# A change to a kernel

A Trainium2 kernel in raw Bass. Each change is traced through the code before it is run; then its result is given, and at the end why.

## The inputs

From the reference program:

~~~python
D_MODEL = 1024
BATCH = 1
SEQ = 256
DEPTH = 2
GRID_W = 64
CTX_LEN = 256
HEAD_DIM = 64
ATTN_SCALE = HEAD_DIM ** -0.5
BLOCK = 128
N_MIX_HEADS = D_MODEL // HEAD_DIM
A_HEADS = N_MIX_HEADS // 2
A_KV_HEADS = A_HEADS // 4
A_WINDOW = 128
B_HEADS = N_MIX_HEADS - A_HEADS
NA_KH_MAX = 8
NA_KW = 16
NA_QCOLS = 16
NA_KCOLS = 32
C_HEADS = D_MODEL // (2 * HEAD_DIM)
C_VDIM = 2 * HEAD_DIM
ROPE_THETA = 10000.0
ROPE_AXIS_DIM = HEAD_DIM // 2
FF_DIM = 256 * math.ceil(8 * D_MODEL / (3 * 256))
N_EXPERTS = 8
TOP_K = 2
EXPERT_FF = 7 * D_MODEL // 2
LN_EPS = 1e-5
N_EVEN = (DEPTH + 1) // 2
N_ODD = DEPTH // 2
DN_ALPHA = (2 * DEPTH) ** 0.25
DN_BETA = (8 * DEPTH) ** -0.25
MASK_VALUE = -1e30
A_Q = A_HEADS * HEAD_DIM
A_KV = A_KV_HEADS * HEAD_DIM
B_W = B_HEADS * HEAD_DIM
AB_SPLITS = [A_Q, A_Q + A_KV, A_Q + 2 * A_KV, A_Q + 2 * A_KV + B_W, A_Q + 2 * A_KV + 2 * B_W]
AB_IN = A_Q + 2 * A_KV + 3 * B_W
AB_OUT = A_Q + B_W
C_QK = C_HEADS * 2 * HEAD_DIM
~~~

The reference program's inputs, by name, type and shape:

~~~text
x: float32 [1, 256, 1024]
c: float32 [1, 1024]
ctx: float32 [1, 256, 1024]
c_ctx: float32 [1024]
w_mod: float32 [2, 1024, 6144]
b_mod: float32 [2, 6144]
ln_g: float32 [2, 2, 1024]
ln_b: float32 [2, 2, 1024]
w_in_ab: float32 [1, 1024, 2304]
w_out_ab: float32 [1, 1024, 1024]
sink_a: float32 [1, 8]
rpb_b: float32 [1, 8, 15, 31]
w_in_c: float32 [1, 1024, 3072]
w_out_c: float32 [1, 1024, 1024]
lam_c: float32 [1, 4, 64]
subln_c: float32 [1, 128]
w_ffn_up: float32 [1, 1024, 5632]
w_ffn_down: float32 [1, 2816, 1024]
w_router: float32 [1, 1024, 8]
w_exp_up: float32 [1, 8, 1024, 7168]
w_exp_down: float32 [1, 8, 3584, 1024]
~~~

## The kernel

This version passes the check below. Parts that the changes do not touch are left out, as marked.

~~~python
import math
from contextlib import ExitStack
import numpy as np
import concourse.bass as bass
from concourse import mybir
F32 = mybir.dt.float32
F32R = mybir.dt.float32r
U32 = mybir.dt.uint32
I32 = mybir.dt.int32
ALU = mybir.AluOpType
ACT = mybir.ActivationFunctionType
AX = mybir.AxisListType
P = 128
# ... lines 14 to 16 left out
CTX = 256
BLK = 4
TOK = BLK * P
# ... lines 20 to 44 left out
MOD_PRE, MOD_ATT, MOD_DOWN = 4, 13, (5, 2)
# ... lines 46 to 51 left out
C_ID, C_ROT, C_MA, C_MB, C_COS, C_SIN, C_IOTA, C_ADD = 0, 128, 256, 768, 832, 1088, 1344, 1352
# ... lines 53 to 116 left out
def trunk(nc, x, ctx_in, vecs, consts, item_consts, w_mod, ln_g, ln_b, w_in_ab, w_out_ab, sink_a, rpb, w_in_c,
          w_out_c, lam_c, subln, w_up, w_down, w_router, w_eup, w_edown, out):
    ctx = ExitStack()
    with ctx:
        base = 16512
        def sb(name, shape, dt, off):
            return nc.alloc_sbuf_tensor_at(name, shape, dt, offset=base + off)
        def sem(name):
            return ctx.enter_context(nc.semaphore(name))
        K = 1024
        X = sb("X", [P, BLK, D], F32, 0)
        HH = sb("HH", [P, KT, TOK], F32R, 16 * K)
        HL = sb("HL", [P, KT, TOK], F32R, 32 * K)
        ROWS_AT = sb("ROWS_AT", [P, KT, TOK], F32, 32 * K)
        RAW = sb("RAW", [P, RING, CW], F32, 48 * K)
        WH = sb("WH", [P, 2, CW], F32R, 80 * K)
        WL = sb("WL", [P, 2, CW], F32R, 96 * K)
        CN = sb("CN", [P, C_ALL], F32, 112 * K)
        o = 112 * K + 5440
        assert 4 * C_ALL <= 5440
        ZERO = sb("ZERO", [P, 512], F32, o); o += 2048
        VT = sb("VT", [P, 160], F32, o); o += 640
        ST = sb("ST", [P, KT, LANE], F32, o); o += 1024
        MODC = sb("MODC", [P, DEPTH, 48, 2], F32, o); o += 768
        SINK = sb("SINK", [P, A_HEADS], F32, o); o += 32
        LAMP = sb("LAMP", [P, 4 * HD], F32, o); o += 1024
        SUBC = sb("SUBC", [P, 1], F32, o); o += 32
        SM = sb("SM", [P, 384], F32, o); o += 1536
        IDX = sb("IDX", [P, 2, 8], U32, o); o += 64
        R0 = 125 * K
        assert o <= R0, o
        F = sb("F", [P, KT, TOK], F32, R0)
        ROWS_PRE = sb("ROWS_PRE", [P, 2, 512], F32, R0 + 58 * K)
        RAWF = sb("RAWF", [P, 2, CW], F32, R0 + 16 * K)
        QT = sb("QT", [P, 8, TOK], F32, R0)
        KTT = sb("KTT", [P, 8, TOK], F32, R0 + 16 * K)
        V0 = sb("V0", [P, BLK, 640], F32, R0 + 32 * K)
        BIAS = sb("BIAS", [P, 2, B_HEADS, SEQ], F32, R0 + 42 * K)
# ... lines 155 to 160 stand in the diff
        OSBX = sb("OSBX", [P, D], F32, R0 + 52 * K)
        VR = sb("VR", [112, P], F32, R0 + 62 * K)
        VRN = sb("VRN", [48, P], F32, R0 + 62 * K + 512)
        ZP = sb("ZP", [B_HEADS * DR, ZL + 1], F32, R0 + 64 * K)
        GT = sb("GT", [P, FT, TOK], F32, R0)
        GH = sb("GH", [P, 2, 4, TOK], F32R, R0 + 44 * K)
        GL = sb("GL", [P, 2, 4, TOK], F32R, 16 * K)
        T = sb("T", [P, 2, 512], F32, R0 + 60 * K)
        GATE = sb("GATE", [P, 2, D], F32, R0 + 64 * K)
        LNR = sb("LNR", [P, 2, D], F32, R0 + 72 * K)
        TMP = sb("TMP", [P, 512], F32, R0 + 80 * K)
        WR = sb("WR", [P, KT, LANE], F32, 113 * K)
        LSUM = sb("LSUM", [P, SEQ], F32, R0 + 48 * K)
        NST = EFT // 4
        up_order = [(0, "g", 0), (0, "g", 1), (1, "g", 0), ("big", "g", 0),
                    (1, "g", 1), (2, "g", 0), (2, "g", 1), ("big", "g", 1),
                    (0, "u", 0), (0, "u", 1), (1, "u", 0), ("big", "u", 0),
                    (1, "u", 1), (2, "u", 0), (2, "u", 1), ("big", "u", 1)]
        order = [(who, what, st, kh) for st in range(NST) for who, what, kh in up_order]
        order += [(who, "d", st, 0) for st in range(NST) for who in (0, 1, "big", 2)]
        order += [(who, "d", st, 1) for st in range(NST) for who in (0, "big", 1)]
        order += [(2, "d", st, 1) for st in range(NST)]
        CPI = len(order)
        BPI = 6 * NST
        SPI = CPI - BPI
# ... lines 186 to 204 left out
        GS = sb("GS", [P, NS, EFT, LANE], F32, R0 + 40 * K)
# ... lines 206 to 223 left out
        NM = lambda g: SM[:, 24 + (g % 2) * 4:28 + (g % 2) * 4]
# ... lines 225 to 227 left out
        RI = lambda g: SM[:, 56 + (g % 2) * 4:60 + (g % 2) * 4]
# ... lines 229 to 252 left out
        PS = ctx.enter_context(nc.psum_tensor("PS", [P, 8, 512], F32))
        fbias = nc.dram_tensor("bias_rows", [B_HEADS * DR, GRID_W, ZL], F32, kind="Internal").ap()
        ident = CN[:, C_ID:C_ID + P]
        def mod_row(n):
            if n < MOD_PRE:
                return ROWS_PRE[:, n % 2, :].rearrange("p (j q) -> p j q", j=4)
            return ROWS_AT[:, n % 2 * 4:n % 2 * 4 + 4, TOK - P:TOK]
# ... lines 260 to 279 left out
        for nh, u, nk, k0 in units:
            rows = w_down[0][k0 * P:(k0 + nk) * P, nh * 512:(nh + 1) * 512]
# ... lines 282 to 300 left out
        for c in range(2, C_MOE):
            loads.append(("weight", c))
            rows_here = {C_OUT0: MOD_ATT, C_DN + DU + 2: 1, C_DN + DU + 3: 1}.get(c, int(C_DN < c <= C_DN + MOD_DOWN[0]))
# ... lines 304 to 309 left out
        def mod_block(n):
            return (0, 2, 1, 3)[n] if n < MOD_PRE else n % NB_MOD
# ... lines 312 to 340 left out
        s_modrow = sem("mod_row_copied")
# ... lines 342 to 362 left out
        s_ptp = sem("probs_transposed")
# ... lines 364 to 369 left out
        s_oth = sem("attention_hi_ready")
        s_otr = sem("attention_split")
# ... lines 372 to 431 left out
        s_sev = sem("small_sums_copied")
        s_stp = sem("small_sums_transposed")
        s_sadd = sem("small_lanes_added")
        s_ssil = sem("small_silu_done")
        s_smul = sem("small_product_ready")
        s_y = sem("expert_out_copied")
        s_gtp = sem("return_matrix_in_psum")
        s_gtc = sem("return_matrix_ready")
        s_sc2 = sem("scattered_in_psum")
        s_myd = sem("expert_out_added")
        s_dve2 = sem("vector_chain_after_experts")
        s_yg = sem("expert_out_gated")
        s_fin = sem("output_half_ready")
        s_out = sem("output_stored")
        s_lam = sem("lambda_exp_input")
        s_lame = sem("lambda_exp_done")
        s_dve = sem("vector_chain")
        groups = [[(b, g) for b in range(4) for g in range(4)], [(b, g) for b in (2, 3) for g in range(4)]]
        NG0 = len(groups[0])
        assert MOD_ATT <= NG0 - 3 and MOD_PRE + MOD_ATT + sum(MOD_DOWN) == DEPTH * NB_MOD
        g_base = [0, NG0]
        pt_base = [0, 4 * NG0]
        NPT = 4 * NG0 + 2 * len(groups[1])
        def n_keys(l, b):
# ... lines 456 to 461 stand in the diff
            return ((0, 1), (6, 7))[q][half]
        def osb1(q):
            return OSB if q == 0 else OSBX
        def ln_blocks(p):
            return (0, 1, 2, 3) if p < 2 else (2, 3)
        h_before = [0, KT, 3 * KT, 5 * KT, 6 * KT]
        ln_before = [0, 4, 8, 10, 12]
        y_read = [0, 8, 16, 20]
        y_before = [0, 8, 8, 12]
        NT0 = 4 + 1 + 4 + 4 + 4 + 4
        NT1 = 8 + 8 + 8
        def half_place(half, dt):
            return (0, 4, 1, 5)[dt // 2] + 2 * half, dt % 2 * 2 * P
        def gate_bank(p, s, half):
            return (0 if p == 1 else 4) + s * 2 + half
        def down_hi(i):
            return GH[:, i % 2, :, :]
        def down_lo(i):
            return GH[:, 0, 2:4, :] if i == 0 else GL[:, i % 2, :, :]
        def y_bank(p, nh, b):
            return ((1 - nh) if p == 1 else nh) * 4 + b
        def head_of(l, g, j):
            if l == 1:
                return 2 * g + j // 2, j % 2, 2 * g + j // 2
# ... lines 486 to 508 left out
        def projection(l):
            every, lat = slice(0, TOK), slice(CTX, TOK)
# ... lines 511 to 623 left out
        def _(gp):
# ... lines 625 to 635 left out
            gp.wait_ge(s_modused, 2 * MOD_PRE)
# ... lines 637 to 659 left out
            for b in (2, 3):
# ... lines 661 to 666 left out
                gp.tensor_tensor(xb, xb, LNR[:, 1, :], ALU.add).then_inc(s_ln, 1)
# ... lines 668 to 671 left out
        def _(pe):
# ... lines 673 to 694 left out
            def turn_tokens(dts):
                pe.wait_ge(s_x, 64)
                for dt in dts:
                    if dt >= 4:
                        pe.wait_ge(s_xt, dt - 3)
                    for b in range(4):
                        last = nc.tensor.transpose(PS[:, (4, 5, 0, 1)[dt % 4], b * P:(b + 1) * P],
                                                   X[:, b, dt * P:(dt + 1) * P], ident)
# ... lines 703 to 736 left out
            def h_phase(h):
                bs = ln_blocks(h) if h == 3 else (0, 1, 2, 3)
                pe.wait_ge(s_ln, ln_before[h])
                for dt in range(KT):
                    if dt >= 4:
                        pe.wait_ge(s_hf, h_before[h] + dt - 3)
                    for b in bs:
                        last = nc.tensor.transpose(PS[:, dt % 4, b * P:(b + 1) * P],
                                                   X[:, b, dt * P:(dt + 1) * P], ident)
                    last.then_inc(s_hps, 1)
            def h_router():
                for b in (2, 3):
                    pe.wait_ge(s_xh, ln_before[2] + b - 1)
                    for dt in range(KT):
                        last = nc.tensor.transpose(PS[:, dt // 4 * 2 + b - 2, dt % 4 * P:(dt % 4 + 1) * P],
                                                   X[:, b, dt * P:(dt + 1) * P], ident)
                        if dt % 4 == 3:
                            last.then_inc(s_hps, 1)
            def h_halves(h):
                for half in range(2):
                    for j in range(2):
# ... lines 758 to 761 left out
                        for dt in range(KT):
                            bank, at = half_place(half, dt)
                            last = nc.tensor.transpose(PS[:, bank, at + j * P:at + (j + 1) * P],
                                                       X[:, b, dt * P:(dt + 1) * P], ident)
                            if j == 1:
                                last.then_inc(s_hps, 1)
            def gates(p):
                l, seg = p // 2, 2 if p % 2 == 0 else 5
                for s, st in ((0, 1), (1, 0)) if l == 0 else ((1, 0),):
                    for half in range(2):
                        for j in range(4):
                            col = MODC[:, l, seg * 8 + half * 4 + j, st:st + 1].to_broadcast([P, P])
                            last = nc.tensor.transpose(PS[:, gate_bank(p, s, half), j * P:(j + 1) * P], col, ident)
# ... lines 775 to 778 left out
            def rope(l, i, tiles):
                for n, tt, j in rope_tiles(l, i):
# ... lines 781 to 783 left out
                    mm(PS[:, 6 + n % 2, 0:SEQ], CN[:, C_ROT:C_ROT + P], tt[:, j, CTX:TOK],
                       start=True, stop=True).then_inc(s_rps, 1)
            def project(l):
# ... lines 787 to 808 left out
                every, lat = slice(0, TOK), slice(CTX, TOK)
# ... lines 810 to 813 left out
                for kind in plan:
                    w = split_ready(c)
                    if kind == "a":
                        tile(TOK, standing(w, plain(0), every))
# ... lines 818 to 846 left out
                            if kh == 1:
                                last.then_inc(s_qps, 1)
                        if kh == 0:
                            last.then_inc(s_khalf, 1)
                        c += 1
                    t[0] += BLK
            def attention0():
                gs = groups[0]
                pe.wait_ge(s_qdr, NT0)
                pe.wait_ge(s_rope, N_ROPE0)
                def scores(gi, b, g, units):
                    nk = n_keys(0, b)
                    for j in units:
                        u = 4 * gi + j
                        if u >= 2:
                            pe.wait_ge(s_scd, u - 1)
                        qt, half, kt = head_of(0, g, j)
                        hp = slice(half * HD, half * HD + HD)
                        mm(PS[:, u % 2, 0:nk], QT[hp, qt, b * P:(b + 1) * P], KTT[hp, kt, 0:nk],
                           start=True, stop=True).then_inc(s_sc, 1)
                def turn(i, b, g, j):
                    nk = n_keys(0, b)
                    n = 4 * i + j
                    pe.wait_ge(s_nrm, n + 1)
                    if n >= 2:
# ... lines 872 to 878 stand in the diff
                    if pair == 0 and i >= 2:
                        pe.wait_ge(s_otr, i - 1)
                    pe.wait_ge(s_ptc, 4 * i + 2 * pair + 2)
                    for kt in range(nk // P):
                        for h in range(2):
                            j = 2 * pair + h
                            last = mm(PS[h * HD:(h + 1) * HD, 4 + i % 2, pair * P:(pair + 1) * P],
                                      values(0, g, j)[:, kt, :], PT0[:, j, kt * P:(kt + 1) * P],
# ... lines 887 to 909 stand in the diff
                pe.wait_ge(s_qdr, NT0 + NT1)
                pe.wait_ge(s_rope, N_ROPE)
                def scores(i):
                    gi, (b, g) = NG0 + i, groups[1][i]
                    for j in range(4):
                        if i >= 1:
                            pe.wait_ge(s_exp, 4 * (gi - 1) + j + 1)
                        qt, half, kt = head_of(1, g, j)
                        hp = slice(half * HD, half * HD + HD)
                        mm(PS[:, S1_BANKS[j], :], QT[hp, qt, b * P:(b + 1) * P], KTT[hp, kt, :],
                           start=True, stop=True).then_inc(s_sc, 1)
                def turn(i):
                    gi = NG0 + i
                    for j in range(2):
                        n = pts_before(gi) + j
                        pe.wait_ge(s_cmb, 2 * i + j + 1)
                        pe.wait_ge(s_ptc, n - 1)
                        for kt in range(4):
                            last = nc.tensor.transpose(PS[:, 2 + n % 2, kt * P:(kt + 1) * P],
                                                       S[:, gi % 2, 2 * j, kt * P:(kt + 1) * P], ident)
                        last.then_inc(s_ptp, 1)
                def weigh(i):
                    gi, (b, g) = NG0 + i, groups[1][i]
                    if i >= 2:
                        pe.wait_ge(s_osb, i - 1)
                    pe.wait_ge(s_otr, NG0)
                    for j in range(2):
                        n = pts_before(gi) + j
                        pe.wait_ge(s_ptc, n + 1)
                        for kt in range(4):
                            last = mm(PS[:, 4 + i % 2, j * P:(j + 1) * P], PT[:, n % 2, kt * P:(kt + 1) * P],
                                      values(1, g, j)[:, kt, :], start=(kt == 0), stop=(kt == 3))
                    last.then_inc(s_ops, 1)
                def turn_block(q):
                    pe.wait_ge(s_ob, q + 1)
                    pe.wait_ge(s_exp, 4 * (NG0 + NG1))
                    for half in range(2):
                        for j in range(4):
                            last = nc.tensor.transpose(PS[:, turn1_bank(q, half), j * P:(j + 1) * P],
                                                       osb1(q)[:, (half * 4 + j) * P:(half * 4 + j + 1) * P], ident)
                        last.then_inc(s_otp, 1)
                scores(0)
                scores(1)
                for i in range(NG1):
                    turn(i)
                    if i + 2 < NG1:
                        scores(i + 2)
# ... lines 957 to 960 left out
            def project_out(l):
                c = C_OUT0 if l == 0 else C_OUT1
                pe.wait_ge(s_otr, 16 if l == 0 else 20)
                pe.wait_ge(s_modc, 2 + MOD_ATT + 2 * l)
# ... lines 965 to 981 left out
            def ffn():
# ... lines 983 to 1003 left out
                for i, (nh, u, nk, k0) in enumerate(units):
                    w = split_ready(c)
                    pe.wait_ge(s_gl, i + 1)
                    if i == DU:
                        pe.wait_ge(s_gate, 8)
                        pe.wait_ge(s_modc, 3 + MOD_ATT)
                    kind = chunks[c][0]
                    for b in range(BLK):
                        tk = slice(b * P, (b + 1) * P)
                        for k in range(nk):
                            last = mm3(PS[:, y_bank(1, nh, b), :], down_hi(i)[:, k, tk], down_lo(i)[:, k, tk],
                                       kview(kind, WH[:, w, :])[:, k, :], kview(kind, WL[:, w, :])[:, k, :],
                                       u == 0 and k == 0, u == DU - 1 and k == nk - 1)
# ... lines 1017 to 1023 left out
                    if 1 <= i <= MOD_DOWN[0]:
                        n = MOD_PRE + MOD_ATT + i - 1
# ... lines 1026 to 1044 left out
            def router():
                pe.wait_ge(s_wr, 16)
                for k in (0, 4, 1, 5, 2, 6, 3, 7):
# ... lines 1048 to 1052 left out
                    last = mm(PS[lane:lane + LANE, 4, 0:SEQ], WR[:, k, :], F[:, k, CTX:TOK],
# ... lines 1054 to 1112 left out
            def experts():
# ... lines 1114 to 1122 left out
                def phases(i):
                    first = isinstance(i, int)
                    def big_up(st, what, kh):
# ... lines 1126 to 1132 left out
                        for k in range(4):
                            kt = kh * 4 + k
                            for s in range(2):
                                sl = slice(s * P, (s + 1) * P)
                                last = mm3(PS[:, 2 * (what == "u") + s, :], HE[:, kt, sl], LE[:, kt, sl],
                                           wh[:, k, :], wl[:, k, :], kt == 0, kt == KT - 1)
# ... lines 1139 to 1154 left out
                    def small_turn(n):
# ... lines 1156 to 1167 left out
                        for ht in range(4):
                            last = nc.tensor.transpose(PS[:, turn_bank(n), ht * P:(ht + 1) * P],
                                                       SST[:, n % 3, ht * P:(ht + 1) * P], ident)
                        last.then_inc(s_stp, 1)
                    def big_turn(st, s):
# ... lines 1173 to 1178 left out
                        for k in range(4):
                            last = nc.tensor.transpose(PS[:, big_turn_bank(st, s), k * P:(k + 1) * P], AF[:, s, k * P:(k + 1) * P], ident)
                        last.then_inc(s_btp, 1)
                    def back_turn(part):
# ... lines 1183 to 1185 left out
                        for m in range(4 * part, min(4 * part + 4, 10)):
                            last = nc.tensor.transpose(PS[:, 6, m % 4 * P:(m % 4 + 1) * P],
                                                       SEL[:, m % 2, m // 2 * P:(m // 2 + 1) * P], ident)
# ... lines 1189 to 1325 left out
        def _(act):
# ... lines 1327 to 1338 left out
            def mod_row_out(n, bank):
                act.wait_ge(s_modused, 2 * n + 2)
                fn(mod_row(n), PS[:, bank, :].rearrange("p (j q) -> p j q", j=4), ACT.Copy)\
                    .then_inc(s_modrow, 1)
# ... lines 1343 to 1346 left out
            def modulate_first(half):
                act.wait_ge(s_xt, KT)
                act.wait_ge(s_modc, half + 1)
                for dt in (4 * half + 2, 4 * half + 3):
                    for s, lo in ((1, 0), (0, CTX)):
                        last = fn(F[:, dt, lo:lo + 256], F[:, dt, lo:lo + 256], ACT.Identity,
                                  bias=MODC[:, 0, dt, s:s + 1], scale=MODC[:, 0, 8 + dt, s:s + 1])
                    last.then_inc(s_hf, 2)
            tokens_out(range(0, 4))
            mod_row_out(0, 6)
            tokens_out(range(4, KT))
            split(1)
            mod_row_out(1, 7)
            modulate_first(0)
            split(2)
            mod_row_out(2, 6)
            mod_row_out(3, 7)
            modulate_first(1)
            def h_phase(h):
                l, seg = h // 2, 3 * (h % 2)
                act.wait_ge(s_modc, 4 + MOD_ATT)
                for dt in range(KT):
                    act.wait_ge(s_hps, h_before[h] + dt + 1)
                    for s, lo in ((1, 0), (0, CTX)):
                        if h == 3 and s == 1:
                            continue
                        last = fn(F[:, dt, lo:lo + 256], PS[:, dt % 4, lo:lo + 256], ACT.Identity,
                                  bias=MODC[:, l, seg * 8 + dt, s:s + 1],
                                  scale=MODC[:, l, (seg + 1) * 8 + dt, s:s + 1])
                    last.then_inc(s_hf, 1)
            def h_router():
                act.wait_ge(s_modf, 1)
                act.wait_ge(s_hps, h_before[3] + 3)
                for dt in range(4):
                    fn(F[:, dt, CTX:TOK].rearrange("p (b q) -> p b q", b=2), PS[:, 0:2, dt * P:(dt + 1) * P],
                       ACT.Identity, bias=MODF[:, 0, dt:dt + 1], scale=MODF[:, 1, dt:dt + 1]).then_inc(s_hf, 1)
            def project(l):
                t = 0 if l == 0 else NT0
                for c, tiles in projection(l):
                    split(c + 2)
                    for cols, dst in tiles:
                        act.wait_ge(s_qps, t + 1)
                        if isinstance(dst, str):
                            for kv in range(A_KV):
                                for half in range(2):
                                    last = fn(KTT[half * HD:(half + 1) * HD, kv, :],
                                              PS[kv * HD:(kv + 1) * HD, tile_bank(l, t), cols], ACT.Copy)
                            last.then_inc(s_qdr, 1)
                        else:
                            fn(dst, PS[:, tile_bank(l, t), cols], ACT.Copy).then_inc(s_qdr, 1)
                        t += 1
            def attention0():
                gs = groups[0]
                def exps(gi, b, j):
# ... lines 1401 to 1407 stand in the diff
                        act.wait_ge(s_nm, gi + 1)
                        fn(SE(gi), SD(gi), ACT.Exp).then_inc(s_sink, 1)
                def block_hi(i):
                    b, g = gs[i]
                    act.wait_ge(s_ops, 2 * i + 2)
                    fn(HH[:, 2 * g:2 * g + 2, b * P:(b + 1) * P],
                       PS[:, 4 + i % 2, 0:256].rearrange("p (j q) -> p j q", j=2), ACT.Copy).then_inc(s_oth, 1)
                act.wait_ge(s_lam, 1)
                fn(LT[:, 2:4], LT[:, 0:2], ACT.Exp).then_inc(s_lame, 1)
                sinks(0, gs[0][1])
                for j in range(4):
# ... lines 1419 to 1436 stand in the diff
                    gi = NG0 + i
                    for j in range(4):
                        act.wait_ge(s_nm, NG0 + 4 * i + j + 1)
                        fn(S[:, gi % 2, j, :], PS[:, S1_BANKS[j], :], ACT.Exp, bias=NM(gi)[:, j:j + 1],
                           scale=SCALE, accum_out=SU(gi)[:, j:j + 1]).then_inc(s_exp, 1)
                def turned(i):
                    for j in range(2):
                        n = pts_before(NG0 + i) + j
                        act.wait_ge(s_ptp, n + 1)
                        fn(PT[:, n % 2, :], PS[:, 2 + n % 2, :], ACT.Copy).then_inc(s_ptc, 1)
                def squares(i):
                    q, g = i // 4, i % 4
                    act.wait_ge(s_osb, i + 1)
                    for h in range(2):
                        at = 2 * g + h
                        fn(TQ[:, :], osb1(q)[:, at * P:(at + 1) * P], ACT.Square,
                           accum_out=SS(q)[:, at:at + 1]).then_inc(s_sqa, 1)
                        act.wait_ge(s_sqa, 2 * i + h + 1)
                def root(q):
                    act.wait_ge(s_ssq, q + 1)
                    fn(SR2(q), SS(q), ACT.Sqrt).then_inc(s_ssr, 1)
                def block_hi(q):
                    b = 2 + q
                    for half in range(2):
                        act.wait_ge(s_otp, 2 * q + half + 1)
# ... lines 1462 to 1464 left out
                exps(0)
                exps(1)
                for i in range(NG1):
                    turned(i)
                    if i + 2 < NG1:
                        exps(i + 2)
# ... lines 1471 to 1490 left out
            def norm_halves(p):
# ... lines 1492 to 1494 left out
                def block(b):
# ... lines 1496 to 1498 left out
                    fn(X[:, b, :], X[:, b, :], ACT.Identity, bias=NMR[:, b:b + 1], scale=RS[:, b:b + 1])\
                        .then_inc(s_xh, 1)
                def modulate(half, dts):
                    for dt in dts:
                        act.wait_ge(s_hps, h_before[h] + half * KT + dt // 2 * 2 + 2)
                        bank, at = half_place(half, dt)
                        fn(F[:, dt, half * CTX:(half + 1) * CTX], PS[:, bank, at:at + CTX], ACT.Identity,
                           bias=MODC[:, l, seg * 8 + dt, 1 - half:2 - half],
# ... lines 1507 to 1514 left out
            def norm_router():
                for i, b in enumerate(ln_blocks(2)):
# ... lines 1517 to 1519 left out
                    fn(X[:, b, :], X[:, b, :], ACT.Identity, bias=NMR[:, b:b + 1], scale=RS[:, b:b + 1])\
# ... lines 1521 to 1536 left out
            def product_hi(i):
                nh, u, nk, k0 = units[i]
                if i >= 2:
                    act.wait_ge(*used[C_DN + i - 2])
                act.wait_ge(s_mul, min(k0 + nk, FT))
                fn(down_hi(i)[:, 0:nk, :], GT[:, k0:k0 + nk, :], ACT.Copy).then_inc(s_gh, 1)
# ... lines 1543 to 1556 left out
            for i in range(len(units)):
                if i == 0:
                    gates(1)
                if 1 <= i <= MOD_DOWN[0]:
                    mod_row_out(MOD_PRE + MOD_ATT + i - 1, i % 2)
                if DU + 2 <= i < DU + 2 + MOD_DOWN[1]:
                    n = DEPTH * NB_MOD - MOD_DOWN[1] + i - DU - 2
                    mod_row_out(n, 4 + n % 2)
# ... lines 1565 to 1574 left out
            fn(EXD, DIF, ACT.Exp).then_inc(s_ge, 1)
            gates(3)
            act.wait_ge(*used[C_MOE - 1])
            def gathered(i, dt):
# ... lines 1579 to 1581 left out
                fn(FE[:, dt, :], ps[:, 0:BIG], ACT.Identity, bias=shift, scale=scale)
                fn(FS[:, dt, :], ps[:, BIG:SLOTS], ACT.Identity, bias=shift, scale=scale).then_inc(s_gev, 1)
# ... lines 1584 to 1596 left out
            for dt in range(KT):
                act.wait_ge(s_gsm, dt // 4 + 1)
                last = fn(FS[:, dt, :], PS[:, 7 if dt < 4 else 6, dt % 4 * NS * LANE:(dt % 4 + 1) * NS * LANE],
                          ACT.Identity, bias=MODC[:, 1, 24 + dt, 0:1], scale=MODC[:, 1, 32 + dt, 0:1])
# ... lines 1601 to 1604 left out
            for kh in range(2):
                for dt in (4 * kh, 4 * kh + 1):
                    act.wait_ge(s_gat, 4 * kh + 2)
                    fn(FE[:, dt, :], PS[:, dt // 2, dt % 2 * BIG:(dt % 2 + 1) * BIG], ACT.Identity,
                       bias=MODC[:, 1, 24 + dt, 0:1], scale=MODC[:, 1, 32 + dt, 0:1]).then_inc(s_gev, 2)
# ... lines 1610 to 1712 left out
        def _(dve):
# ... lines 1714 to 1732 left out
            for l in range(DEPTH):
                for seg in (1, 4):
                    at = VT[:, l * 48 + seg * 8:l * 48 + seg * 8 + 8]
                    link(v.tensor_scalar(at, at, 1.0, None, ALU.add))
            mod_batches = [0]
            def mod_columns(n0, n1, bank):
# ... lines 1739 to 1743 left out
                v.tensor_tensor(MODC[:, l, nb:ne, :], ps, VT[:, l * 48 + nb:l * 48 + ne].unsqueeze(2)
                                .to_broadcast([P, ne - nb, 2]), ALU.add).then_inc(s_modc, 1)
            def first_columns(half, bank):
# ... lines 1747 to 1749 left out
                v.tensor_tensor(pick(MODC[:, 0, 0:16, :].rearrange("p n s -> p (n s)"), 2), pick(PS[:, bank, 0:32], 2),
                                pick(VT[:, 0:16], 1).to_broadcast([P, 2, 4, 2]), ALU.add).then_inc(s_modc, 1)
            def first_split(half):
                for j in range(4):
                    dt = 4 * half + j
                    if j < 2:
                        for s, lo in ((1, 0), (0, CTX)):
                            last = v.tensor_scalar(F[:, dt, lo:lo + 256], F[:, dt, lo:lo + 256], MODC[:, 0, 8 + dt, s:s + 1],
                                                   MODC[:, 0, dt, s:s + 1], ALU.mult, ALU.add)
# ... lines 1759 to 1779 left out
            def mask_biases():
                dve.wait_ge(s_bl, 16 * ROWS * ROWS)
                for b in range(2):
                    rows = BIAS[:, b, :, :].rearrange("p h (r c) -> p (h r) c", r=ROWS)
                    mask = CN[:, C_MB:C_MB + GRID_W].unsqueeze(1).to_broadcast([P, B_HEADS * ROWS, GRID_W])
                    link(v.scalar_tensor_tensor(rows, rows, 1.0 / SCALE, mask, ALU.mult, ALU.add))
            def fold(l, seg, j):
# ... lines 1787 to 1791 left out
                link(v.tensor_tensor(shift, shift, tmp, ALU.add))
                return v.tensor_tensor(scale, scale, g, ALU.mult)
            def h_halves(h):
                for half in range(2):
                    toks = slice(half * CTX, (half + 1) * CTX)
# ... lines 1797 to 1800 left out
                                        HH[:, k:k + 2, toks].bitcast(F32), ALU.subtract).then_inc(s_hr, 1)
            def spread(p, b):
                xb = X[:, b, :]
                dve.wait_ge(s_lnr, 32 * (p + 1))
                dve.wait_ge(s_hps, h_before[p + 2])
                link(v.tensor_tensor(xb, xb, LNR[:, 0, :], ALU.mult))
                v.tensor_tensor(xb, xb, LNR[:, 1, :], ALU.add).then_inc(s_ln, 1)
            def rope(l, i):
                cos, sin = CN[:, C_COS:C_COS + SEQ], CN[:, C_SIN:C_SIN + SEQ]
                turned = OSB if l == 0 else OSBX
                for n, tt, j in rope_tiles(l, i):
                    t = tt[:, j, CTX:TOK]
                    dve.wait_ge(s_rps, n + 1)
                    if n >= 1:
                        dve.wait_ge(s_rope, n)
                    link(v.tensor_tensor(turned[:, 0:SEQ], PS[:, 6 + n % 2, 0:SEQ], sin, ALU.mult))
                    link(v.tensor_tensor(t, t, cos, ALU.mult))
                    v.tensor_tensor(t, t, turned[:, 0:SEQ], ALU.add).then_inc(s_rope, 1)
            def attention0():
                gs = groups[0]
                n_sink = [0]
                dve.wait_ge(s_zero, 1)
                def front(gi, b, g):
                    nk = n_keys(0, b)
                    two = b >= 2
# ... lines 1826 to 1846 stand in the diff
                    top = MX(gi)[:, 0:4]
                    if two:
                        link(v.reduce_max(MM(gi), MX(gi).rearrange("p (j t) -> p j t", t=2), AX.X))
                        top = MM(gi)
                    if g < 2:
                        link(v.tensor_tensor(MM(gi), top, SINK[:, 4 * g:4 * g + 4], ALU.max))
                        top = MM(gi)
                        link(v.tensor_tensor(SD(gi), SINK[:, 4 * g:4 * g + 4], top, ALU.subtract))
                    v.tensor_scalar(NM(gi), top, -1.0, None, ALU.mult).then_inc(s_nm, 1)
                def normalise(i):
                    b, g = gs[i]
                    nk = n_keys(0, b)
                    if g < 2:
                        n_sink[0] += 1
                        dve.wait_ge(s_sink, n_sink[0])
                    for pair in range(2):
                        two = slice(2 * pair, 2 * pair + 2)
                        dve.wait_ge(s_exp, 4 * i + 2 * pair + 2)
                        if g < 2:
# ... lines 1866 to 1872 stand in the diff
                    dve.wait_ge(s_oth, i + 1)
                    hd = HH[:, 2 * g:2 * g + 2, b * P:(b + 1) * P]
                    v.tensor_tensor(HL[:, 2 * g:2 * g + 2, b * P:(b + 1) * P],
# ... lines 1876 to 1882 stand in the diff
                for i, (b, g) in enumerate(gs):
                    if i + 1 < len(gs):
                        front(i + 1, *gs[i + 1])
                    if i >= 1:
                        block_lo(i - 1)
# ... lines 1888 to 1895 stand in the diff
                fold(1, 0, 1).then_inc(s_fold, 1)
            def attention1():
                def front(i):
                    gi = NG0 + i
                    for j in range(4):
                        dve.wait_ge(s_sc, 4 * gi + j + 1)
                        link(v.reduce_max(MX(gi)[:, j:j + 1], PS[:, S1_BANKS[j], :], AX.X))
                        v.tensor_scalar(NM(gi)[:, j:j + 1], MX(gi)[:, j:j + 1], -SCALE, None, ALU.mult)\
                            .then_inc(s_nm, 1)
                def combine(i):
                    gi = NG0 + i
                    dve.wait_ge(s_exp, 4 * gi + 4)
                    if i >= 2:
                        dve.wait_ge(s_osb, i - 1)
                    link(v.reciprocal(RI(gi), SU(gi)))
                    r = RI(gi).rearrange("p (h i) -> p h i", i=2)
                    sums = SU(gi).rearrange("p (h i) -> p h i", i=2)
                    link(v.scalar_tensor_tensor(r[:, :, 1], r[:, :, 1], LAM, sums[:, :, 0], ALU.mult, ALU.mult))
                    for h in range(2):
                        p0, p1 = S[:, gi % 2, 2 * h, :], S[:, gi % 2, 2 * h + 1, :]
                        v.scalar_tensor_tensor(p0, p1, RI(gi)[:, 2 * h + 1:2 * h + 2], p0, ALU.mult, ALU.add)\
                            .then_inc(s_cmb, 1)
                def back(i):
                    gi, g = NG0 + i, i % 4
                    dve.wait_ge(s_ops, 2 * NG0 + i + 1)
                    r = RI(gi).rearrange("p (h i) -> p h i", i=2)
# ... lines 1922 to 1924 left out
                def mean_squares(q):
                    dve.wait_ge(s_sqa, 8 * (q + 1))
                    v.tensor_scalar(SS(q), SS(q), 1.0 / P, EPS, ALU.mult, ALU.add).then_inc(s_ssq, 1)
# ... lines 1928 to 1933 left out
                def block_lo(q):
                    b = 2 + q
                    for half in range(2):
                        dve.wait_ge(s_oth, NG0 + 2 * q + half + 1)
                        dst = slice(half * 4, half * 4 + 4)
                        v.scalar_tensor_tensor(HL[:, dst, b * P:(b + 1) * P],
                                               PS[:, turn1_bank(q, half), :].rearrange("p (j q) -> p j q", j=4),
                                               SUBC[:, :], HH[:, dst, b * P:(b + 1) * P].bitcast(F32),
                                               ALU.mult, ALU.subtract).then_inc(s_otr, 1)
# ... lines 1943 to 1945 left out
                for i in range(NG1):
# ... lines 1947 to 1955 left out
                    if i == 6:
                        block_lo(0)
                mean_squares(1)
                block_scale(1)
                block_lo(1)
# ... lines 1961 to 1964 left out
            def residual_block(p, nh, b, between=None):
# ... lines 1966 to 1978 left out
                v.scalar_tensor_tensor(X[:, b, half], X[:, b, half], ALPHA, tmp[:, :],
                                       ALU.mult, ALU.add).then_inc(s_yread, 1)
                dve.wait_ge(s_yread, y_read[p] + nh * len(bs) + i + 1)
                link(v.bn_stats(ST6[:, i, nh * 6:nh * 6 + 6], X[:, b, half]))
            def norm_halves(p):
                def variance(b):
                    link(v.bn_aggr(MV[:, b, :], ST6[:, b, :]))
                    v.tensor_scalar(SV[:, b:b + 1], MV[:, b, 1:2], EPS, None, ALU.add).then_inc(s_var, 1)
# ... lines 1987 to 1998 left out
            def norm_router():
                def variance(b):
                    link(v.bn_aggr(MV[:, b, :], ST6[:, b - 2, :]))
                    v.tensor_scalar(SV[:, b:b + 1], MV[:, b, 1:2], EPS, None, ALU.add).then_inc(s_var, 1)
# ... lines 2003 to 2012 left out
                for dt in range(4, KT):
                    dve.wait_ge(s_hps, h_before[3] + 4)
                    v.tensor_scalar(F[:, dt, CTX:TOK].rearrange("p (b q) -> p b q", b=2),
                                    PS[:, 2:4, (dt - 4) * P:(dt - 3) * P], MODF[:, 1, dt:dt + 1], MODF[:, 0, dt:dt + 1],
                                    ALU.mult, ALU.add).then_inc(s_hfv, 1)
            def fold_router():
# ... lines 2019 to 2021 left out
                v.tensor_tensor(MODF[:, 0, :], MODF[:, 0, :], shift, ALU.add)
# ... lines 2023 to 2050 left out
            def product_lo(i):
                nh, u, nk, k0 = units[i]
# ... lines 2053 to 2055 left out
                v.tensor_tensor(down_lo(i)[:, 0:nk, :], GT[:, k0:k0 + nk, :], down_hi(i)[:, 0:nk, :].bitcast(F32),
# ... lines 2057 to 2074 left out
            for i in range(len(units)):
# ... lines 2076 to 2078 left out
                if i == MOD_DOWN[0] - 1:
                    n = MOD_PRE + MOD_ATT
# ... lines 2081 to 2084 left out
                if i == DU + 3:
                    n = DEPTH * NB_MOD
                    mod_columns(n - MOD_DOWN[1], n, 6)
                    dve.wait_ge(s_modc, 3 + MOD_ATT)
# ... lines 2089 to 2104 left out
            v.tensor_tensor(MASKS, OH[:, :, 0, :], OH[:, :, 1, :], ALU.add).then_inc(s_rm, 1)
# ... lines 2106 to 2111 left out
            v.tensor_scalar(KEYC, counts, float(NE), CM[0:NC, M_KEY:M_KEY + 1], ALU.mult, ALU.add)
            link(v.scalar_tensor_tensor(KEYR, rows, float(NE), CM[0:NC, M_KROW:M_KROW + NE], ALU.mult, ALU.add))
# ... lines 2114 to 2122 left out
            for t in range(PARTS // 2):
                v.scalar_tensor_tensor(pos[:, :, :, t], ranks, 1.0 - t * LANE, MASKS, ALU.add, ALU.mult)
# ... lines 2125 to 2128 left out
            v.tensor_scalar(TAB[:, 0:1], NIT[0:1, :], -1.0, None, ALU.add)
            for t in range(PARTS // 2, PARTS):
                last = v.scalar_tensor_tensor(pos[:, :, :, t], ranks, 1.0 - t * LANE, MASKS, ALU.add, ALU.mult)
# ... lines 2132 to 2136 left out
            link(v.tensor_scalar(POS, POS, -1.0, None, ALU.add))
            dve.wait_ge(s_tb, 1)
            n = (NS + 1) * NI
            v.tensor_scalar(TAB[:, TC:TC + n], PS[0:1, 3, 32:32 + n], float(NC), None, ALU.add)
# ... lines 2141 to 2174 left out
            def add_back(part, bank, count):
                dve.wait_ge(s_sc2, count)
                v.tensor_tensor(ACC[part][:, :], ACC[part][:, :], PS[:, bank, :], ALU.add).then_inc(s_myd, 1)
            def blend(n, nh):
# ... lines 2179 to 2183 left out
                link(v.scalar_tensor_tensor(X[:, b, half], X[:, b, half], ALPHA, TMP3[:, :], ALU.mult, ALU.add))
                if nh == 0:
                    link(v.bn_stats(ST6[:, n, 0:6], X[:, b, half]))
            def last_sums(i):
# ... lines 2188 to 2194 left out
                for n in range(2):
                    half = X[:, 2 + n, 512:1024]
                    dve.wait_ge(s_sc2, i * 4 + 3 + n)
                    link(v.tensor_tensor(half, half, PS[:, (7, 1)[n], :], ALU.add))
                    link(v.bn_stats(ST6[:, n, 6:12], half))
                    link(v.bn_aggr(MV[:, n, :], ST6[:, n, :]))
                    v.tensor_scalar(SV[:, n:n + 1], MV[:, n, 1:2], EPS, None, ALU.add).then_inc(s_var, 1)
                dve.wait_ge(s_lnr3, 32)
                for n in range(2):
# ... lines 2204 to 2207 left out
                    for h in range(2):
                        cols = slice(h * 512, (h + 1) * 512)
                        v.scalar_tensor_tensor(X[:, 2 + n, cols], X[:, 2 + n, cols], RS[:, n:n + 1], LNR3[:, 1, cols],
                                               ALU.mult, ALU.add).then_inc(s_fin, 1)
# ... lines 2212 to 2214 left out
            link(v.tensor_scalar(SUD, EXD, 1.0, None, ALU.add))
# ... lines 2216 to 2218 left out
            link(v.tensor_tensor(GW, OHW[:, :, 0, :], OHW[:, :, 1, :], ALU.add))
            def gathered_odd(kh):
                for dt in (4 * kh + 2, 4 * kh + 3):
                    dve.wait_ge(s_gat, 4 * kh + 4)
                    v.tensor_scalar(FE[:, dt, :], PS[:, dt // 2, dt % 2 * BIG:(dt % 2 + 1) * BIG],
                                    MODC[:, 1, 32 + dt, 0:1], MODC[:, 1, 24 + dt, 0:1], ALU.mult, ALU.add)\
# ... lines 2225 to 2234 left out
            def phases(i):
# ... lines 2236 to 2256 left out
                def small_add(n, dst):
                    dve.wait_ge(s_stp, i * (6 * NST) + (n + 1))
                    v.tensor_reduce(dst, PS[:, turn_bank(n), :].rearrange("p (k l t) -> p k t l", k=4, l=4), AX.X, ALU.add)\
# ... lines 2260 to 2264 left out
                def small_product(st, j):
                    gs = GS[:, j, 4 * st:4 * st + 4, :]
                    small_add(6 * st + 3 + j, gs)
                    dve.wait_ge(s_ssil, i * (3 * NST) + (3 * st + j + 1))
                    dve.wait_ge(s_sadd, i * (6 * NST) + (6 * st + 3 + j + 1))
                    v.tensor_tensor(gs, gs, SSIL[:, j, :].rearrange("p (k t) -> p k t", k=4),
# ... lines 2271 to 2349 left out
~~~

## The check

Each version is built for the chip and then run in the instruction-level simulator with its race detector on. The run must end, and the outputs must be finite and agree with the reference within bounds. A version can fail by a data race, a semaphore race, a deadlock, NaN or inf, wrong values, a read of memory that it has not written, or a refusal by the build. The simulator fills memory that was never written with NaN and refuses most reads of bytes that still belong to an earlier tile.

## Change 1, to the kernel above

~~~diff
--- before.py
+++ after.py
@@ -155,6 +155,7 @@
         V1 = sb("V1", [P, BLK, D], F32, R0 + 32 * K)
         TQ = sb("TQ", [P, P], F32, R0 + 48 * K)
         S = sb("S", [P, 2, 4, 512], F32, R0 + 58 * K)
+        SX = sb("SX", [P, 4, 512], F32, 80 * K)
         PT = sb("PT", [P, 2, 512], F32, R0 + 74 * K)
         PT0 = sb("PT0", [P, 4, 512], F32, R0 + 74 * K)
         OSB = sb("OSB", [P, D], F32, R0 + 78 * K)
@@ -456,6 +457,8 @@
             return CTX if l == 0 and b < 2 else TOK
         def pts_before(gi):
             return 4 * gi if gi <= NG0 else 4 * NG0 + 2 * (gi - NG0)
+        def probs0(gi):
+            return SX[:, :, :] if gi % 3 == 2 else S[:, gi % 3, :, :]
         S1_BANKS = (0, 1, 7, 6)
         NG1 = len(groups[1])
         def turn1_bank(q, half):
@@ -872,7 +875,7 @@
                         pe.wait_ge(s_ptc, n - 1)
                     for kt in range(nk // P):
                         last = nc.tensor.transpose(PS[:, 2 + n % 2, kt * P:(kt + 1) * P],
-                                                   S[:, i % 2, j, kt * P:(kt + 1) * P], ident)
+                                                   probs0(i)[:, j, kt * P:(kt + 1) * P], ident)
                     last.then_inc(s_ptp, 1)
                 def weigh(i, b, g, pair):
                     nk = n_keys(0, b)
@@ -887,23 +890,24 @@
                                       start=(kt == 0), stop=(kt == nk // P - 1))
                     last.then_inc(s_ops, 1)
                 scores(0, *gs[0], range(4))
+                scores(1, *gs[1], range(4))
                 for i, (b, g) in enumerate(gs):
-                    if i + 1 < len(gs):
-                        scores(i + 1, *gs[i + 1], (0, 1))
+                    if i + 2 < len(gs):
+                        scores(i + 2, *gs[i + 2], (0, 1))
                     if 1 <= i <= MOD_ATT:
                         if i >= 2:
                             pe.wait_ge(s_modc, i + 1)
                         mod_columns(MOD_PRE + i - 1, 6).then_inc(s_modcol, 1)
                     if i < MOD_ATT:
                         mod_half(MOD_PRE + i, 0, 7)
-                    if i + 1 < len(gs):
-                        scores(i + 1, *gs[i + 1], (2, 3))
                     turn(i, b, g, 0)
                     turn(i, b, g, 1)
                     if i < MOD_ATT:
                         mod_half(MOD_PRE + i, 1, 7)
                     turn(i, b, g, 2)
                     turn(i, b, g, 3)
+                    if i + 2 < len(gs):
+                        scores(i + 2, *gs[i + 2], (2, 3))
                     weigh(i, b, g, 0)
                     weigh(i, b, g, 1)
             def attention1():
@@ -1401,7 +1405,7 @@
                     nk = n_keys(0, b)
                     if j == 0:
                         act.wait_ge(s_nm, gi + 1)
-                    fn(S[:, gi % 2, j, 0:nk], S[:, gi % 2, j, 0:nk], ACT.Exp, bias=NM(gi)[:, j:j + 1],
+                    fn(probs0(gi)[:, j, 0:nk], probs0(gi)[:, j, 0:nk], ACT.Exp, bias=NM(gi)[:, j:j + 1],
                        accum_out=SU(gi)[:, j:j + 1]).then_inc(s_exp, 1)
                 def sinks(gi, g):
                     if g < 2:
@@ -1419,18 +1423,18 @@
                     exps(0, gs[0][0], j)
                 for i, (b, g) in enumerate(gs):
                     nk = n_keys(0, b)
+                    if i + 1 < len(gs):
+                        sinks(i + 1, gs[i + 1][1])
+                        for j in range(4):
+                            exps(i + 1, gs[i + 1][0], j)
                     for j in range(4):
                         n = 4 * i + j
                         act.wait_ge(s_ptp, n + 1)
                         if i >= 1 and j % 2 == 0:
                             act.wait_ge(s_ops, 2 * (i - 1) + j // 2 + 1)
                         fn(PT0[:, j, 0:nk], PS[:, 2 + n % 2, 0:nk], ACT.Copy).then_inc(s_ptc, 1)
-                        if j == 1 and i < MOD_ATT:
-                            mod_row_out(MOD_PRE + i, 7)
-                    if i + 1 < len(gs):
-                        sinks(i + 1, gs[i + 1][1])
-                        for j in range(4):
-                            exps(i + 1, gs[i + 1][0], j)
+                    if i < MOD_ATT:
+                        mod_row_out(MOD_PRE + i, 7)
                     block_hi(i)
             def attention1():
                 def exps(i):
@@ -1826,21 +1830,21 @@
                     for j in range(4):
                         u = 4 * gi + j
                         dve.wait_ge(s_sc, u + 1)
-                        if j == 0 and gi >= 2:
-                            dve.wait_ge(s_ptp, pts_before(gi - 1))
+                        if j == 0 and gi >= 3:
+                            dve.wait_ge(s_ptp, pts_before(gi - 2))
                         mx = MX(gi)
                         if two:
                             add = CN[:, C_MA + (b - 2) * SEQ:C_MA + (b - 1) * SEQ] if g < 2 else \
                                 BIAS[:, b - 2, 4 * (g - 2) + j, :]
-                            v.tensor_tensor_reduce(out=S[:, gi % 2, j, CTX:TOK], in0=PS[:, u % 2, CTX:TOK], in1=add,
+                            v.tensor_tensor_reduce(out=probs0(gi)[:, j, CTX:TOK], in0=PS[:, u % 2, CTX:TOK], in1=add,
                                                    scale=SCALE, scalar=-3e38, op0=ALU.add, op1=ALU.max,
                                                    accum_out=mx[:, 2 * j:2 * j + 1])
-                            v.tensor_tensor_reduce(out=S[:, gi % 2, j, 0:CTX], in0=PS[:, u % 2, 0:CTX],
+                            v.tensor_tensor_reduce(out=probs0(gi)[:, j, 0:CTX], in0=PS[:, u % 2, 0:CTX],
                                                    in1=ZERO[:, 0:CTX], scale=SCALE, scalar=-3e38, op0=ALU.add,
                                                    op1=ALU.max, accum_out=mx[:, 2 * j + 1:2 * j + 2])\
                                 .then_inc(s_scd, 1)
                         else:
-                            v.tensor_tensor_reduce(out=S[:, gi % 2, j, 0:nk], in0=PS[:, u % 2, 0:nk],
+                            v.tensor_tensor_reduce(out=probs0(gi)[:, j, 0:nk], in0=PS[:, u % 2, 0:nk],
                                                    in1=ZERO[:, 0:nk], scale=SCALE, scalar=-3e38, op0=ALU.add,
                                                    op1=ALU.max, accum_out=mx[:, j:j + 1]).then_inc(s_scd, 1)
                     dve.wait_ge(s_scd, 4 * gi + 4)
@@ -1866,7 +1870,7 @@
                             link(v.tensor_tensor(SU(i)[:, two], SU(i)[:, two], SE(i)[:, two], ALU.add))
                         link(v.reciprocal(RI(i)[:, two], SU(i)[:, two]))
                         for j in (2 * pair, 2 * pair + 1):
-                            v.tensor_scalar(S[:, i % 2, j, 0:nk], S[:, i % 2, j, 0:nk], RI(i)[:, j:j + 1], None,
+                            v.tensor_scalar(probs0(i)[:, j, 0:nk], probs0(i)[:, j, 0:nk], RI(i)[:, j:j + 1], None,
                                             ALU.mult).then_inc(s_nrm, 1)
                 def block_lo(i):
                     b, g = gs[i]
@@ -1876,7 +1880,6 @@
                                     PS[:, 4 + i % 2, 0:256].rearrange("p (j q) -> p j q", j=2),
                                     hd.bitcast(F32), ALU.subtract).then_inc(s_otr, 1)
                 front(0, *gs[0])
-                normalise(0)
                 dve.wait_ge(s_lame, 1)
                 link(v.tensor_tensor(LAM, LT[:, 3:4], LT[:, 2:3], ALU.subtract))
                 link(v.tensor_scalar(LAM, LAM, -LAM_INIT, None, ALU.add))
@@ -1888,8 +1891,7 @@
                     if 1 <= i <= MOD_ATT:
                         n = MOD_PRE + i - 1
                         mod_columns(n, n + 1, 6)
-                    if i + 1 < len(gs):
-                        normalise(i + 1)
+                    normalise(i)
                 block_lo(NG0 - 1)
                 dve.wait_ge(s_modc, 2 + MOD_ATT)
                 fold(0, 3, 0)
~~~

### Trace

1. The diff in order.
- New `SX`, [P,4,512] F32, 8192 bytes per partition at 80K.
- New `probs0(gi)`: `S` slot 0 or 1, or `SX` when `gi % 3 == 2`.
- PE `turn` reads `probs0(i)`.
- PE loop: scores run two groups ahead. Units 2 and 3 move from before `turn(i,b,g,0)` to after `turn(i,b,g,3)`. Banks 0/1, `s_sc`, `s_scd`.
- ACT `exps` uses `probs0`. The loop does exps(i+1) before the copies of group i, and `mod_row_out` comes after all four copies (bank 7, `s_modrow`).
- DVE `front` uses `probs0`, with its `s_ptp` wait relaxed to group gi-3. `normalise` uses `probs0` and runs for group i instead of i+1.

2. Rotation of the probability slots. Does `front(3)` overwrite slot 0 too early? It waits for `s_ptp >= pts_before(1)` = 4, which is all four transposes of group 0. `front(5)` takes SX and waits for `pts_before(3)` = 12, so group 2 has been turned. `front(15)` takes slot 0 and waits for 52, so group 12 is turned. `S` is indexed only by 0 or 1. The reuse distance is three and the wait matches it.

3. The small statistics. `NM` has parity `g % 2`, and `RI` likewise. `front(i+1)` writes NM of the other parity while exps(i) may still be reading its own. NM(i+1) overwrites NM(i-1), whose exps were awaited through `s_exp` in `normalise(i-1)`, earlier on the DVE queue. NM is therefore safe. The definitions of `MX`, `SU`, `SD` and `SE` are left out. SU(i+1), written by ACT, would replace SU(i-1) if it has two slots. That one was last read in `normalise(i-1)`, and ACT's exps(i+1) waits for `s_nm` from `front(i+1)`, which follows on DVE. This holds as well.

4. Score banks. Unit u uses bank u%2 and waits for `s_scd >= u-1`, the drain of unit u-2. At the start, `scores(0)` and `scores(1)` run as far as u=7, which needs scd 6. `front(0)` supplies 4 and `front(1)`, at DVE i=0, supplies the rest. Between them DVE waits for `s_lame`, which ACT raises before sinks and exps, and `s_lam` was moved by nothing in the diff. The start gets through.

5. Deadlock in a middle trip, i=5. PE: scores(7,(0,1)) with u=28 needs scd 27, which is front(6) through unit 2. front(6) is at DVE i=5, its scores were all issued in PE trip 4, and its `s_ptp` wait is 16, already met. Next, `turn(5,...)` needs `s_nrm` 21 to 24 from normalise(5). That needs exps(5), done in ACT trip 4. DVE's `block_lo(4)` needs `s_oth` 5, and ACT's block_hi(4) needs the ops of weigh(4), issued in PE trip 4. Then scores(7,(2,3)) with u=30 needs scd 29. That is unit 0 of front(7) at DVE i=6, behind block_lo(4) and normalise(5) only. weigh(5) waits for `s_otr >= 4`, which is block_lo(3) at DVE i=4. No cycle shows. Last trips: i=14 and i=15 issue no scores, and normalise(15) runs with no `front` before it. This too drains.

6. The modulation rows. ACT copies row n from bank 7 to `mod_row(n)`. For n >= 4 that is `ROWS_AT[:, n % 2 * 4:n % 2 * 4 + 4, TOK - P:TOK]`. `ROWS_AT` and `HL` both sit at 32K with shape [P,KT,TOK], so the rows occupy HL's tokens 384:512, which is block b=3. Which write of HL first lands there? Group 12 is (3,0). `block_lo(12)` writes `HL[:, 0:2, 384:512]`. The last attention row is `MOD_PRE + 12` = 16, an even number, so it lies in kt 0:4 of the same columns. The two ranges overlap in kt 0 and 1.

7. When is row 16 read? On PE at i=13: `mod_columns(MOD_PRE + i - 1, 6)`, n=16. The body of this PE helper is left out, but it turns the copied row into columns in bank 6 for `MODC`, so it is the reader of `mod_row(16)`. When is it overwritten? On DVE at i=13: `front(14)`, then `block_lo(12)`, and only afterwards DVE's own `mod_columns`, which is the routine that follows the PE result. DVE's column wait therefore comes too late to protect the row.

8. What ordered them before? The old PE trip 13 was scores(14,(0,1)), mod_columns(16), then scores(14,(2,3)). DVE's `front(14)` waited for `s_sc` of units 58 and 59, raised after the row had been read, since PE matmuls complete in program order as the Trainium skill's TensorE page states. Only then came `block_lo(12)`. So that wait was the guard.

9. And now? Units 56 and 57 are issued at the head of PE trip 12, and 58 and 59 after turn(12,...,3), all before mod_columns(16) in trip 13. `front(14)` can finish without it. `block_lo(12)` then waits only for `s_oth >= 13`. ACT raises that in block_hi(12) after `s_ops >= 26`, meaning weigh(12), also in PE trip 12. No wait on the DVE path covers any PE instruction of trip 13. In the other direction, PE trip 13 does scores(15,(0,1)), needing scd 58 and then 59, from front(14), and then the row read with `s_modc >= 14`, met at DVE i=12. It does not wait for `s_otr` of group 12 before reading. The DVE write of HL and the PE read of ROWS_AT are unordered both ways.

10. Are earlier rows affected? Row 15 at PE i=12 uses kt 4:8, and block_lo(11) belongs to b=2, columns 256:384, so there is no overlap. `assert MOD_ATT <= NG0 - 3` gives 13 <= 13, so only the last row meets block 3, and it does.

11. SX against `WH`. `WH` spans 80K to 96K and CW is 2048 words, so SX covers WH slot 0 exactly. ACT's project does `split(c + 2)` ahead of attention, which suggests that output weights may already be standing in WH. If they occupy slot 0, group 2's scores destroy them and the output projection is wrong. The body of `split`, the chunk numbering and the slot rule are left out, so this remains a strong second suspicion.

12. Operand rules. SX is plain SBUF F32, read by DVE, ACT and PE in the same forms as S. Nothing there offends, and all of `0:nk` is written by `front` before use.

13. Weighing. The lost order between PE's read of row 16 and DVE's `block_lo(12)` exists on every schedule, because no semaphore path joins them, and the race detector should report it during attention 0. The WH alias depends on unseen lines. The forecast is a data race on the bytes shared by HL and ROWS_AT.

Verdict before the run: it fails with a data race (chance of passing: 5 in 100).

### Result

The version failed with a data race.

~~~text
RaceCondition: Single-core race (core 0)
WRITE(HL_51) without proper synchronization with prior op READ(ROWS_AT_52) which is PE instruction #1095, but this WRITE is only synchronized with PE instructions through #1092.
Prior Instruction I-4556 :  PE Matmult wait:S[mod_row_copied]>=17 out=[dt.float32@PS_set+3104:[[4096, 128], [1, 2]]] in=[dt.float32@CN_56_set+1352:[[1354, 128], [1, 2]], dt.float32@ROWS_AT_52_set+384:[[4096, 128], [1, 128]]] start_tensor_calc=True stop_tensor_calc=True tile_size=(128, 128) tile_position=(0, 0) 
Current Instruction I-15694 : DVE TensorTensor wait:S[attention_hi_ready]>=13 out=[dt.float32r@HL_51_set+384:[[4096, 128], [512, 2], [1, 128]]] in=[dt.float32@PS_set+2048:[[4096, 128], [1, 256]], dt.float32@HH_50_set+384:[[4096, 128], [512, 2], [1, 128]]] op=AluOpType.subtract  update:S[attention_split]++1
~~~

## Trying a fix

Steps 6 to 9 found it. The read by PE #1095 is `mod_columns(16, 6)` in trip 13, with `mod_row_copied>=17`. The DVE write waiting for `attention_hi_ready>=13` is `block_lo(12)` on HL. Its wait covers PE only through #1092; the DVE column step must come first.

~~~diff
--- before.py
+++ after.py
@@ -1887,9 +1887,9 @@
                     if i + 1 < len(gs):
                         front(i + 1, *gs[i + 1])
-                    if i >= 1:
-                        block_lo(i - 1)
                     if 1 <= i <= MOD_ATT:
                         n = MOD_PRE + i - 1
                         mod_columns(n, n + 1, 6)
+                    if i >= 1:
+                        block_lo(i - 1)
                     normalise(i)
                 block_lo(NG0 - 1)
~~~

DVE `mod_columns(16, 17, 6)` likely waits for `s_modcol`, which PE raises after reading row 16; `block_lo(12)` then follows it. PE reaches that read with `front(i + 1)` done and needs no `block_lo(i - 1)`, so no cycle appears. No count changes. The main risk is the alias of `SX` with slot 0 of `WH`, if the output weights already stand there. That keeps the odds near even. Chance of passing: 50 in 100.

The patched version passed the check.

The run confirms that the new order closes the race and brings no deadlock in the simulator; the patched version was not run on a chip. The patch cures the fault, resting on the left-out wait in DVE's `mod_columns`. It holds `block_lo(i - 1)` behind the column step in trips 1 to 13, where only trip 13 needs it, and keeps the third slot and the scores two groups ahead. The feared alias of `SX` with `WH` gave no wrong values.

## Why change 1 failed

The deciding rule is the message's own: one engine's write must be synchronized with another engine's prior read of the same bytes. The skill's architecture page calls unsynced concurrent access to the same memory a real hazard, so a run on a chip could compute a wrong modulation column. Before the change, `scores(14, (2, 3))` followed the row read on PE, and `front(14)` needed those scores before `block_lo(12)` could run.

The trace in hindsight. The forecast was right: the run failed with the race on `HL` and `ROWS_AT` that steps 6 to 9 predicted.

Step 9 says scores(15,(0,1)) is "needing scd 58 and then 59". Units 60 and 61 wait for `u - 1`, so 59 and 60; both still come from `front(14)`.

Step 5 says unit 0 of front(7) is "behind block_lo(4) and normalise(5) only". DVE trip 5 also runs `mod_columns(8, 9, 6)` between them.

Step 11's doubt is settled for the simulator: the patched version keeps `SX` over `WH` slot 0 and passes with right values, so that alias is no second fault there. It rested on left-out lines, as did step 3 on `SU` and step 7 on PE's `mod_columns` body.

To carry over. When scores are issued further ahead, list every read that stood before them on the PE queue, and check whether the consumer's wait for those scores was the only guard of bytes that two names share, as with `HL` and `ROWS_AT`.
